# Transformer block with sigmoid-scan attention, windowed pooling branch, and squared-ReLU MLP

A Trainium2 kernel in Tile, and a series of changes to it. Each change is traced through the code, then its result is given.

The kernel runs one layer in phases: input normalisation with the u and v projections, the q, k and gate projections, attention, then the output mix and the MLP, with most fp32 matmuls made from high and low float32r parts. In `phase_project` each entry of `PAIRS` multiplies a 2x2 block of weights by a 2x2 block of activations with seven half-size products, and yields four outputs: two features by two token halves. For q and k each output passes through a `staged` tile of pool `mx` to `qscr`; for the gates it goes straight to `gscr`. The generator `later` is advanced once per product from the second pair on, and prepares value differences in `sscr` and the pooling windows in `yscr` in tiles of the same pool, whose tags `m0` to `m3` have one slot each. Slots, semaphores and the order of overlapping accesses are derived from the traced code, and a tile's slot is freed after its last access.

## The inputs

The reference program's inputs, by name, type and shape:

~~~text
x: float32 [1, 1024, 1024]
g_pre_mix: float32 [1024]
w_in: float32 [1024, 2048]
w_pool_mix: float32 [4, 128, 128]
pool_scale: float32 [512]
w_br_pool: float32 [512, 1024]
w_br_sb: float32 [512, 1024]
w_gate: float32 [1024, 2048]
b_gate: float32 [2048]
w_out: float32 [1024, 1024]
g_post_mix: float32 [1024]
g_pre_mlp: float32 [1024]
w_up: float32 [1024, 4096]
w_down: float32 [4096, 1024]
g_post_mlp: float32 [1024]
~~~

## The kernel

This version passes the check below. Parts that the changes do not touch are left out, as marked.

~~~python
import contextlib
import itertools
import concourse.bass as bass
import concourse.tile as tile
from concourse import mybir
F32 = mybir.dt.float32
F32R = mybir.dt.float32r
BF16 = mybir.dt.bfloat16
AF = mybir.ActivationFunctionType
ALU = mybir.AluOpType
PSUM = bass.MemoryType.PSUM
DRAM = bass.MemoryType.DRAM
VS = 33
LAG = 4
ROWS = (7, 6, 5, 4, 3, 2, 1, 0)
WS = {7: 7.0, 6: 6.2, 5: 5.4, 4: 4.6, 3: 3.0, 2: 2.2, 1: 1.5, 0: 0.8}
P = 128
H = 512
NK = 8
EPS = 1e-6
TABLES = "natural_log_exp_and_others"
N_U, N_QK, N_V, N_G, N_BR, N_OUT, N_UP, N_DN = 4, 8, 4, 16, 8, 8, 32, 32
O_U = 0
O_QK = O_U + N_U
O_V = O_QK + N_QK
O_G = O_V + N_V
O_BR = O_G + N_G
O_OUT = O_BR + N_BR
O_UP = O_OUT + N_OUT
O_DN = O_UP + N_UP
N_W = O_DN + N_DN
V_PRE_MIX, V_POST_MIX, V_PRE_MLP, V_POST_MLP, V_PSC, V_BG, N_VEC = 0, 8, 16, 24, 32, 36, 52
class Block:
# ... lines 34 to 42 left out
    def prep(self, key, g, cols=None):
        nc = self.nc
        hi = self.wp.tile([P, 1024], F32R, name="whi", tag="whi", bufs=3)
        lo = self.wp.tile([P, 1024], F32R, name="wlo", tag="wlo", bufs=3)
        raw = self.wp.tile([P, 1024], F32, name="wraw", tag="wraw", bufs=2)
# ... lines 48 to 52 left out
    def weights(self, key, ahead=1):
        i = self.order_at[key]
        while self.next_prep <= min(i + ahead, len(self.order) - 1):
            self.prep(*self.order[self.next_prep])
            self.next_prep += 1
        return self.prepped[key]
    @staticmethod
    def pair(i):
        return i, i + 16
    def set_order(self, order):
        self.order = order
        self.order_at = {o[0]: i for i, o in enumerate(order)}
        assert len(self.order_at) == len(order)
    def mm3(self, ps, terms, first=True, last=True):
        nc = self.nc
        n = len(terms)
        for i, (wh, wl, rh, rl) in enumerate(terms):
# ... lines 70 to 75 left out
            self.last_mm = nc.tensor.matmul(ps, wl, rh, start=False, stop=last and i == n - 1).ins
    def dense_steps(self, ps, wt, rhs, c0=0, cn=H):
        wh, wl = wt
        rh, rl = rhs
        for k in range(NK):
            a, b, c = slice(k * P, k * P + P), slice(c0, c0 + cn), (k == 0, k == NK - 1)
            self.mm3(ps, [(wh[:, a], wl[:, a], rh[:, k, b], rl[:, k, b])], *c)
            self.tick()
            yield
    def dense(self, ps, wt, rhs, c0=0, cn=H):
        for _ in self.dense_steps(ps, wt, rhs, c0, cn):
            pass
    def beside(self, gen):
        self.side, self.steps = gen, 0
        self.side_at = next(gen, None)
    def tick(self):
        self.steps += 1
        while self.side_at is not None and self.steps >= self.side_at:
            self.side_at = next(self.side, None)
    def finish_side(self):
        while self.side_at is not None:
            self.side_at = next(self.side, None)
    def rstd(self, ms, pool, tmp, n=H, bufs=2, out=None, b=None):
        nc = self.nc
        y = out if out is not None else pool.tile([P, H], F32, name="ny", tag="ny", bufs=bufs)[:, :n]
        b = b if b is not None else pool.tile([P, H], F32, name="nb", tag=tmp[0], bufs=tmp[1])[:, :n]
# ... lines 102 to 111 left out
    def channel_sum(self, ps, acc, pool, tag, bufs):
        nc = self.nc
        hi, lo = (pool.tile([P, H], F32R, name=f"acc_{n}", tag=tag, bufs=bufs) for n in ("hi", "lo"))
        nc.scalar.copy(hi, acc)
        nc.vector.tensor_sub(lo, acc, hi.bitcast(F32))
        nc.tensor.matmul(ps, self.ones_r, hi, start=True, stop=False)
        nc.tensor.matmul(ps, self.ones_r, lo, start=False, stop=True)
    def build(self):
# ... lines 120 to 130 left out
        cp = tc.alloc_tile_pool(name="const", bufs=1, side="left")
        self.wp = tc.alloc_tile_pool(name="weights", bufs=1, side="left")
        self.big = tc.alloc_tile_pool(name="big", bufs=1, side="left")
        dp = tc.alloc_tile_pool(name="scratch", bufs=1, space=DRAM)
        self.gscr = [dp.tile([P, 1024], F32, name=f"gscr{i}") for i in range(16)]
        self.yscr = [[dp.tile([P, 1024], F32R, name=f"yscr{i}_{j}") for j in range(2)] for i in range(4)]
        self.pscr = [[dp.tile([P, 4, H], F32, name=f"pscr{i}_{j}") for i in range(4)] for j in range(2)]
        self.ascr = [[dp.tile([P, 4, H], F32, name=f"ascr{f}_{h}") for h in range(2)] for f in range(8)]
        self.tscr = [dp.tile([P, 4, H], F32, name=f"tscr{f}") for f in range(4)]
        self.wscr = [[dp.tile([P, 4, 512], F32, name=f"wscr{n}_{q}") for q in range(4)] for n in range(4)]
        self.wsums = self.weight_sums()
        self.uscr = [dp.tile([P, 1024], F32, name=f"uscr{i}") for i in range(4)]
        self.qscr = [[dp.tile([P, 2, 1024], F32, name=f"qscr{i}_{j}") for j in range(4)] for i in range(2)]
        self.vscr = dp.tile([1 + P * NK, H], F32, name="vscr")
        self.sscr = [dp.tile([P, 1024], F32, name=f"sscr{t}") for t in range(NK)]
        self.bscr = [[dp.tile([P, H], F32, name=f"bscr{e}_{h}") for h in range(2)] for e in range(8)]
        self.xscr = [[dp.tile([P, H], F32, name=f"xscr{h}_{e}") for e in range(8)] for h in range(2)]
        self.vt = cp.tile([P, N_VEC], F32, name="vt")
        nc.scalar.preload_act_table_set(TABLES)
        self.ones_r = cp.tile([P, P], F32R, name="ones")
        self.ones = self.ones_r.bitcast(F32)
        self.pad = cp.tile([P, 8], F32, name="pad")
        self.eps = cp.tile([P, 1], F32, name="eps")
        nc.vector.memset(self.eps, EPS)
        self.gn = cp.tile([P, 32], F32, name="gn")
        self.eye = cp.tile([P, P], F32, name="eye")
        self.past = cp.tile([P, 1024], mybir.dt.uint8, name="past")
        self.rcnt = cp.tile([P, 16], F32, name="rcnt")
        self.rp = tc.alloc_tile_pool(name="row", bufs=1, side="left")
        self.rb = [self.rp.tile([P, H], F32, name=f"rb{h}") for h in range(2)]
        self.rcol = cp.tile([P, NK], F32, name="rcol")
        self.vlast = cp.tile([P, 8, NK], F32, name="vlast")
        edge = tc.alloc_tile_pool(name="edge", bufs=1, side="right")
        self.edge = edge.tile([P, 24], F32, name="edge")
        self.dps = tc.alloc_tile_pool(name="att_d", bufs=2, space=PSUM)
        self.zps = tc.alloc_tile_pool(name="att_z", bufs=1, space=PSUM)
        self.mx = tc.alloc_tile_pool(name="mx", bufs=1, side="right")
# ... lines 168 to 177 left out
    def phase_in(self):
        tc, nc = self.tc, self.nc
        kw = dict(side="right", reuse_waits="tile")
        self.tops = tc.alloc_tile_pool(name="tops", bufs=1, side="right")
        early = {
            n: self.tops.tile([P, 4, H], F32, name=f"early_{n}", tag=n) for n in ("t2_hi", "t2_lo", "t4_hi", "t4_lo")
        }
        pa = tc.alloc_tile_pool(name="in_a", bufs=1, side="right")
        parts = {(h, k): pa.tile([P, 2, H], F32, name=f"x{h}_{k}") for h in range(2) for k in range(0, 6 + 2 * (h == 0), 2)}
        parts[1, 6] = self.mx.tile([P, 2, H], F32, name="x1_6", tag="m3")
# ... lines 188 to 191 left out
        def load(h, k, n):
            nc.sync.dma_start(parts[h, k - k % 2][:, k % 2 : k % 2 + n, :], self.x[h][:, k : k + n, :])
        us = []
        for g in range(3):
            if g < 2:
                raw = self.wp.tile([P, 1024], F32, name="wraw", tag="wraw", bufs=2)
            else:
                raw = early["t2_hi"][:, 0:2, :].rearrange("p k n -> p (k n)")
            us.append((
                raw,
                self.wp.tile([P, 1024], F32R, name="whi", tag="whi", bufs=3),
                self.wp.tile([P, 1024], F32R, name="wlo", tag="wlo", bufs=3),
# ... lines 204 to 206 left out
        def load_w(eng, g, a, b):
            return eng.dma_start(us[g][0][:, a:b], self.w[O_U + g][:, a:b])
# ... lines 209 to 236 left out
        nc.gpsimd.memset(past, 1.0)
        nc.gpsimd.affine_select(
            out=past, in_=past, pattern=[[1, 1024]], compare_op=ALU.is_ge, fill=0.0, base=P - 1024,
            channel_multiplier=-1,
        )
        nc.gpsimd.tensor_copy(self.past, past)
        zero = early["t2_lo"][:, 1, :].bitcast(BF16)[:, :H]
        nc.vector.memset(zero, 0.0)
        idle = self.zps.tile([P, H], F32, name="idle", tag="o", bufs=1)
# ... lines 246 to 250 left out
        for h in range(2):
            hi = self.big.tile([P, NK, H], F32R, name=f"hT_hi{h}", tag=f"big_hi{h}")
            lo = self.big.tile([P, NK, H], F32R, name=f"hT_lo{h}", tag=f"big_lo{h}")
            hT.append((hi, lo))
            for k in range(NK):
                g = self.gn[:, k : k + 1]
                nc.scalar.activation(hi[:, k, :], xs[h][k], AF.Copy, scale=g)
                nc.vector.scalar_tensor_tensor(
                    out=lo[:, k, :], in0=xs[h][k], scalar=g, in1=hi[:, k, :].bitcast(F32),
                    op0=ALU.mult, op1=ALU.subtract,
                )
            for k in range(NK):
                sq = next(squares) if k else accs[h]
                nc.scalar.activation(sq, xs[h][k], AF.Square)
                if k:
                    nc.vector.tensor_add(accs[h], accs[h], sq)
        def stats(h):
            ms = self.zps.tile([P, H], F32, name="ms", tag="o", bufs=1)
            nc.tensor.matmul(ms, self.ones, accs[h], start=True, stop=True)
            self.rstd(ms, None, None, out=self.rb[h], b=early["t4_hi"][:, 2 + h, :])
        def columns(h):
            rt = self.zps.tile([P, H], F32, name="rt", tag="o", bufs=1)
            for j in range(4):
                nc.tensor.transpose(rt[:, j * P : j * P + P], self.rb[h][:, j * P : j * P + P], self.eye)
            nc.vector.tensor_copy(
                self.rcol[:, 4 * h : 4 * h + 4].rearrange("p (j o) -> p j o", o=1),
                rt.rearrange("p (j o) -> p j o", o=P)[:, :, 0:1],
            )
        def evac():
            self.turn += 1
            return self.mx.tile([P, H], F32, name="ev", tag=f"m{self.turn % 3}")
        def u_out(g, ps):
            for h, d in ps:
                s = evac()
                nc.vector.tensor_mul(s, d, self.rb[h])
                nc.gpsimd.dma_start(self.uscr[g][:, h * H : h * H + H], s)
        d2 = [self.dps.tile([P, H], F32, name="du", tag="d") for _ in range(2)]
        zu = [self.zps.tile([P, H], F32, name="zu", tag="z", bufs=3) for _ in range(3)]
        zu.append(self.zps.tile([P, H], F32, name="zu", tag="at", bufs=2))
        dst = [d2, zu[:2], zu[2:]]
        gens = [self.dense_steps(dst[g][0], self.weights(("u", g), 0), hT[0]) for g in range(3)]
        for k in range(NK):
            for g in gens:
                next(g)
        for g in gens:
            next(g, None)
        def stats_side():
            yield 2
            stats(0)
            yield 14
            stats(1)
# ... lines 302 to 309 left out
        def v_weights(m):
            raw = self.wp.tile([P, 1024], F32, name="wraw", tag="wraw", bufs=2)
            j, k = m // 2, 2 * (m % 2)
            for grp in range(2):
                nc.sync.dma_start(
                    raw.rearrange("p (k g n) -> p k g n", k=2, g=2)[:, :, grp, :],
                    self.w[O_V + 2 * grp + j][:, k * 256 : k * 256 + 512].rearrange("p (k n) -> p k n", k=2),
                )
            vw[m] = self.split_weights(raw, self.wp, "w", 3)
        for h in range(2):
            d = self.dps.tile([P, H], F32, name="du", tag="d")
# ... lines 321 to 327 left out
        def normed(h, k):
            nc.vector.scalar_tensor_tensor(
                out=xs[h][k], in0=xs[h][k], scalar=self.gn[:, k : k + 1], in1=self.rb[h],
                op0=ALU.mult, op1=ALU.mult,
            )
        def v_out(h, j, d):
            t = 4 * h + j
            s = evac()
            nc.scalar.activation(s, d, AF.Copy, scale=self.rcol[:, t : t + 1])
            nc.gpsimd.dma_start(self.vscr[1 + t * P : 1 + t * P + P, :], s)
        def v_steps(h, order, banks):
            for m in order:
# ... lines 340 to 351 left out
        banks = [self.zps.tile([P, H], F32, name="dv", tag=t, bufs=n) for t, n in (("z", 3),) * 3 + (("at", 2),)]
        gen = v_steps(0, (0, 1, 2, 3), banks)
        v_weights(1)
        for m in range(4):
            if m < 2:
                v_weights(2 + m)
            next(gen)
            for k in range(2 * m, 2 * m + 2):
                normed(0, k)
        next(gen, None)
        b = [self.big.tile([P, NK, H], F32R, name=f"h_{n}0", tag=f"big_{n}0") for n in ("hi", "lo")]
        self.operand("b11", b, 0)
        self.operand("b21", b, 4)
        for k in range(NK):
            self.fill_operand(("b11", "b21")[k // 4], k % 4, xs[0][k])
        for n in ("t2", "t3", "t4"):
            self.operand(n, [self.tops.tile([P, 4, H], F32R, name=f"h{n}_{i}", tag=f"{n}_{i}") for i in ("hi", "lo")])
        self.sw_pools = [self.tops, None]
        banks = [self.dps.tile([P, H], F32, name="dv", tag="d") for _ in range(2)]
        banks += [self.zps.tile([P, H], F32, name="dv", tag=t, bufs=n) for t, n in (("z", 3), ("at", 2))]
# ... lines 372 to 374 left out
        for m in range(4):
            next(gen)
            if m == 0:
                v_weights(0)
            else:
                next(first)
            k = m
            normed(1, k)
# ... lines 383 to 385 left out
            nc.vector.scalar_tensor_tensor(
                out=t2, in0=x00[k], scalar=-1.0, in1=t3, op0=ALU.mult, op1=ALU.subtract
            )
            nc.vector.scalar_tensor_tensor(
                out=t4, in0=t2, scalar=-1.0, in1=x01[k], op0=ALU.mult, op1=ALU.subtract
            )
            nc.vector.tensor_sub(x10[k], x00[k], x10[k])
            for n, t in (("t2", t2), ("t3", t3), ("t4", t4)):
                self.fill_operand(n, k, t)
        next(gen, None)
        for g in range(8):
            nc.gpsimd.dma_start(
                self.vlast[64:128, g, :], self.vscr[P : P * NK + 1 : P, 64 * g : 64 * g + 64].rearrange("i d -> d i")
            )
        self.run(first)
        b = [self.big.tile([P, NK, H], F32R, name=f"h_{n}1", tag=f"big_{n}1") for n in ("hi", "lo")]
# ... lines 402 to 408 left out
    PAIRS = [("q", 0), ("k", 0), ("q", 1), ("k", 1)] + [("g", i) for i in range(8)]
    def sw_granules(self, n):
        a = O_QK if n == 0 else O_G + 4 * (n - 1)
        return a, a + (4 if n == 0 else 8)
    def sw_weights(self, i):
# ... lines 414 to 416 left out
        for g in self.sw_granules(n):
            if next(self.raws) < 2 or self.sw_pools[1] is None:
                t = self.wp.tile([P, 1024], F32, name="wraw", tag="wraw", bufs=2)
            else:
                t = self.sw_pools[1].tile([P, 1024], F32, name="wrawx", tag="wrawx")
            nc.sync.dma_start(t, self.w[g + e])
# ... lines 423 to 439 left out
    def staged(self, shape, dt, name):
        self.turn += 1
        return self.mx.tile(shape, dt, name=name, tag=f"m{self.turn % 2}")
    def result(self, kind, f, h, t, sign):
        nc = self.nc
        c = slice(h * H, h * H + H)
        if kind == "g":
            nc.scalar.activation(t, t, AF.Sigmoid, bias=self.vt[:, V_BG + f : V_BG + f + 1], scale=sign)
            return nc.gpsimd.dma_start(self.gscr[f][:, c], t)
        sc = sign * (0.125 if kind == "q" else 1.0)
        e = self.staged([P, 2, H], F32R, f"{kind}s")
        nc.scalar.activation(e[:, 0, :], t, AF.Copy, scale=sc)
        nc.vector.scalar_tensor_tensor(
            out=e[:, 1, :], in0=t, scalar=sc, in1=e[:, 0, :].bitcast(F32), op0=ALU.mult, op1=ALU.subtract
        )
        return nc.gpsimd.dma_start(self.qscr[kind == "k"][f][:, :, c], e.bitcast(F32))
    def later(self):
        nc = self.nc
        for t in range(NK):
            p = self.mx.tile([P, 2, H], F32, name="vpair", tag="m2")
            for j in range(2):
                nc.sync.dma_start(p[:, j, :], self.vscr[t * P + j : t * P + j + P, :])
            yield
            yield
            e = p[:, 0, :]
            nc.vector.tensor_sub(e, e, p[:, 1, :])
            e = e.rearrange("p (h x) -> p h x", h=8)
            v = self.mx.tile([P, 8, P], F32R, name="vs", tag="m3")
            nc.scalar.copy(v[:, :, 0:64], e)
            nc.vector.tensor_sub(v[:, :, 64:128], e, v[:, :, 0:64].bitcast(F32))
            nc.gpsimd.dma_start(self.sscr[t], v.rearrange("p h x -> p (h x)").bitcast(F32))
            yield
        def whole(n, dt=F32, name="ps"):
            return self.mx.tile([P, 1024], dt, name=name, tag=f"m{n}")
        wm = whole(0)[:, :512].rearrange("p (g n) -> p g n", g=4)
        nc.sync.dma_start(wm, self.wmix)
        wmh, wml = (self.rp.tile([P, 4, P], F32R, name=f"wm{n}", tag=f"rb{n}") for n in range(2))
        nc.scalar.copy(wmh, wm)
        nc.vector.tensor_sub(wml, wm, wmh.bitcast(F32))
        yield
        for g in range(4):
            u = whole(0, name="u")
            nc.sync.dma_start(u, self.uscr[g])
            yield
            yield
            yield
            cur, n = u, 0
            for i in range(g + 1):
                sh = 1 << i
                n = 1 + i % 2
                nxt = whole(n, name="win")
                nc.vector.tensor_add(nxt[:, sh:], cur[:, sh:], cur[:, : 1024 - sh])
                nc.vector.tensor_copy(nxt[:, :sh], cur[:, :sh])
                cur = nxt
                yield
            w = 1 << (g + 1)
            nc.vector.scalar_tensor_tensor(
                out=cur[:, w:], in0=cur[:, w:], scalar=1.0 / w, in1=u[:, w:], op0=ALU.mult, op1=ALU.subtract
            )
            nc.vector.tensor_mul(cur[:, :w], cur[:, :w], self.rcnt[:, :w])
# ... lines 500 to 502 left out
            ph, pq = whole(3 - n, F32R, "ph"), whole(3, F32R, "pq")
            nc.scalar.copy(ph, cur)
            nc.vector.tensor_sub(pq, cur, ph.bitcast(F32))
            yield
            for h in range(2):
                c = slice(h * H, h * H + H)
                d = self.zps.tile([P, H], F32, name="dm", tag="o", bufs=1)
                self.mm3(d, [(wmh[:, g, :], wml[:, g, :], ph[:, c], pq[:, c])])
                nc.scalar.activation(cur[:, c].bitcast(F32R), d, AF.Copy, scale=sc)
                nc.vector.scalar_tensor_tensor(
                    out=u[:, c].bitcast(F32R), in0=d, scalar=sc, in1=cur[:, c], op0=ALU.mult, op1=ALU.subtract
                )
                yield
            for t, scr in zip((cur, u), self.yscr[g]):
                nc.gpsimd.dma_start(scr.bitcast(F32), t)
    def run(self, gen):
        for _ in gen:
            pass
    def phase_project(self):
        tc, nc = self.tc, self.nc
        pw = tc.alloc_tile_pool(name="sw", bufs=1, side="right", reuse_waits="tile")
        self.sw_pools[1] = pw
        def part(name):
            return pw.tile([P, H], F32, name=name, tag=name, bufs=1 + (name == "u"))
        banks = itertools.cycle([(self.dps, "d", 2), (self.zps, "at", 2), (self.zps, "z", 3)])
        bg = self.later()
        nxt = iter(())
        def product(w, at, name):
            pool, tag, n = next(banks)
            d = pool.tile([P, H], F32, name="sw", tag=tag, bufs=n)
            self.half(d, w, at, name)
            next(nxt, None)
            if i > 0:
                next(bg, None)
            return d
        for i, (kind, f1) in enumerate(self.PAIRS):
            f2 = f1 + (8 if kind == "g" else 2)
            w = self.sw[i]
            nxt = self.sw_weights(i + 1) if i + 1 < len(self.PAIRS) else iter(())
            u, c11, v, c22 = (part(n) for n in ("u", "c11", "v", "c22"))
            nc.scalar.copy(u, product(w["a1"], 0, "b11"))
            nc.vector.tensor_add(c11, u, product(w["a1"], 512, "b21"))
            done = self.result(kind, f1, 0, c11, 1.0)
            for _ in range(3):
                with tc.issue_after(done.ins):
                    next(self.wsums, None)
            nc.vector.tensor_add(u, u, product(w["sb"], 0, "t2"))
            nc.vector.tensor_add(v, u, product(w["sa"], 0, "t3"))
# ... lines 551 to 557 left out
            self.result(kind, f1, 1, u, 1.0)
        self.run(bg)
        self.v = [
            self.big.tile([P, 4, 8, P], F32R, name=f"v{i}", tag=f"big_{n}1") for i, n in enumerate(("hi", "lo"))
        ]
        self.y = [self.big.tile([P, 4, 1024], F32R, name=f"y{n}", tag=f"big_{n}0") for n in ("hi", "lo")]
        for i in range(4):
            for t, scr in zip(self.y, self.yscr[i]):
                nc.gpsimd.dma_start(t[:, i, :].bitcast(F32), scr.bitcast(F32))
        for h in range(2):
            self.load_head(h, 0, self.mx)
        pw.release()
        self.tops.release()
        for t in range(NK):
            nc.sync.dma_start(
                self.v[t // 4][:, t % 4].rearrange("p h x -> p (h x)").bitcast(F32), self.sscr[t]
            )
    def load_head(self, h, g, pool=None):
        nc = self.nc
        if pool is None:
            qq = self.qp.tile([P, 2, H], F32R, name="qq", tag="qq", bufs=3)
            k = self.qp.tile([P, 1024], F32R, name="kk", tag="kk", bufs=2)
        else:
            qq = pool.tile([P, 2, H], F32R, name="qq", tag=f"m{2 * h}")
            k = pool.tile([P, 1024], F32R, name="kk", tag=f"m{2 * h + 1}")
# ... lines 583 to 585 left out
        for n in range(2):
            p = slice(64 * n, 64 * n + 64)
            nc.sync.dma_start(qq[p, 0, :].bitcast(F32), sq[:, n, c])
            nc.sync.dma_start(qq[p, 1, :].bitcast(F32), sq[:, 1 - n, c])
            nc.sync.dma_start(k[p, : c.stop].bitcast(F32), sk[:, n, : c.stop])
        self.heads[(h, g)] = (qq, k)
    def att_scores(self, h, i):
# ... lines 593 to 596 left out
        tl = self.tp.tile([P, (j + 5) * P], F32, name="T", tag=f"T{j}", bufs=2)
        tt = slice(j * P, j * P + P)
        past = self.past[:, 1024 - w :]
        low = min(H, w - 2 * P) if w > H else 0
        for c, n in ((low, w - low), (0, low)):
            if n == 0:
                continue
            top = c == low
            cols = slice(c, c + max(256, n))
            z = self.zps.tile([P, H], F32, name="z", tag="z", bufs=3)
            zz = z[:, : max(256, n)]
            m = nc.tensor.matmul(zz, qq[:, 0, tt], k[:, cols], start=True, stop=False)
            if top:
                self.marks.append(m)
            nc.tensor.matmul(zz, qq[:, 1, tt], k[:, cols], start=False, stop=True)
            f = tl[:, c : c + n]
            self.after = nc.scalar.activation(f, z[:, :n], AF.Sigmoid, scale=-1.0)
            nc.vector.tensor_tensor_scan(
                f[:, ::-1], f[:, ::-1], past[:, c : c + n][:, ::-1], 1.0 if top else tl[:, c + n : c + n + 1],
                ALU.mult, ALU.max,
            )
        return tl
    def att_steps(self, h, g, a):
        nc = self.nc
        o = self.zps.tile([P, H], F32, name="o", tag="o", bufs=1)
        for s in range(4 * g + 4):
            r0 = max(0, s - 4 * g)
            at = self.zps.tile([P, H], F32, name="at", tag="at", bufs=2)
            hi = self.tp.tile([P, H], F32R, name="ahi", tag="ahi", bufs=2)
            lo = self.tp.tile([P, H], F32R, name="alo", tag="alo", bufs=2)
            for r in range(r0, 4):
                t = nc.tensor.transpose(at[:, r * P : r * P + P], a[r][:, s * P : s * P + P], self.eye)
            self.marks.append(t)
            self.pump(self.w_out)
            c0, c = min(r0, 2) * P, r0 * P
            if r0 == 3:
                nc.gpsimd.memset(hi[:, c0:c].bitcast(F32), 0.0)
                nc.gpsimd.memset(lo[:, c0:c].bitcast(F32), 0.0)
            nc.scalar.copy(hi[:, c:], at[:, c:])
            nc.vector.tensor_sub(lo[:, c:], at[:, c:], hi[:, c:].bitcast(F32))
            self.att_products()
            self.pending = (h, g, s, o, hi, lo, c0)
            yield
    def att_products(self):
        nc = self.nc
        if self.pending is None:
            return
        h, g, s, o, hi, lo, c0 = self.pending
        self.pending = None
        last = s == 4 * g + 3
        v = self.v[s // 4][:, s % 4, h, :]
        for part in (hi, lo):
            t = nc.tensor.matmul(
                o[:, c0:], v, part[:, c0:], start=s == 0 and part is hi, stop=last and part is lo
            )
        self.marks.append(t)
        if not last:
            return
        b, p = 64 * (h % 2), h // 2
        if h % 2 == 0:
            self.oT = self.sp.tile([P, H], F32, name="oT", tag="oT", bufs=2)
        for c in (0, 256):
            u = self.sp.tile([P, 256], F32, name="ou", tag="ou", bufs=1)
            for j in (0, P):
                i = (g * H + c + j) // P
                nc.scalar.activation(
                    u[64:128, j : j + P], o[64:128, c + j : c + j + P], AF.Identity, bias=self.vlast[64:128, h, i : i + 1]
                )
            nc.vector.tensor_add(self.oT[b : b + 64, c : c + 256], o[0:64, c : c + 256], u[64:128, :])
        if g == 0:
            nc.gpsimd.memset(self.oT[b : b + 64, 0:1], 0.0)
        if h % 2:
            oh, ol = (self.op.tile([P, H], F32R, name=f"o{n}{p}", tag=f"o{n}{p}") for n in "hl")
            nc.scalar.copy(oh, self.oT)
            nc.vector.tensor_sub(ol, self.oT, oh.bitcast(F32))
            self.oo[(p, g)] = (oh, ol)
    def pump(self, share):
        self.credit += share
        while self.credit >= 1.0 and self.queue:
            self.credit -= 1.0
            self.advance()
        if not self.queue:
            self.credit = 0.0
    def advance(self):
        item = self.queue[0]
        next(item[0])
        item[1] -= 1
        if item[1] == 0:
            self.run(item[0])
            self.queue.pop(0)
    def staged_in(self, src):
        t = self.gp.tile([P, H], F32, name="gt", tag="gt", bufs=4)
        self.nc.gpsimd.dma_start(t, src)
        return t
    def job_pool(self, e, h):
# ... lines 692 to 700 left out
        nc.vector.tensor_mul(t, t, d)
        nc.gpsimd.dma_start(self.bscr[e][h], t)
    def job_merge(self, e, h):
        nc = self.nc
# ... lines 705 to 715 left out
        if h not in self.mg:
            self.mg[h] = [
                self.big.tile([P, NK, H], F32R, name=f"mg_{n}{h}", tag=f"big_{n}{h}") for n in ("hi", "lo")
            ]
        hi, lo = self.mg[h]
        nc.scalar.copy(hi[:, e, :], t)
        nc.vector.tensor_sub(lo[:, e, :], t, hi[:, e, :].bitcast(F32))
    def mix_out(self, mix, e, d, acc, first, pool, tag):
        nc = self.nc
        nc.scalar.copy(mix[e], d)
        sq = acc if first else pool.tile([P, H], F32, name="sq", tag=tag, bufs=2)
        nc.scalar.activation(sq, d, AF.Square)
        if not first:
            nc.vector.tensor_add(acc, acc, sq)
    def job_out(self, e):
        if e == 0:
            self.mix0 = []
            for i in range(4):
                t = self.mx.tile([P, 2, H], F32, name=f"mix0_{i}", tag=f"m{i}")
                self.mix0 += [t[:, 0, :], t[:, 1, :]]
            self.rb = [self.rp.tile([P, H], F32, name=f"rb{h}", tag=f"rb{h}") for h in range(2)]
# ... lines 737 to 740 left out
    def phase_attention(self):
        tc, nc = self.tc, self.nc
        kw = dict(side="right", reuse_waits="tile")
        self.op = tc.alloc_tile_pool(name="oo", bufs=1, **kw)
        self.gp = tc.alloc_tile_pool(name="gt", bufs=1, **kw)
        self.qp = tc.alloc_tile_pool(name="qk", bufs=1, **kw)
        self.tp = tc.alloc_tile_pool(name="att", bufs=1, **kw)
        self.sp = tc.alloc_tile_pool(name="att_s", bufs=1, **kw)
        self.oo, self.mg = {}, {}
        self.bank = lambda: self.dps.tile([P, H], F32, name="dbr", tag="d")
# ... lines 751 to 757 left out
        for g in range(2):
# ... lines 759 to 762 left out
            n = sum(f[1] for f in self.queue)
            cost = {i: 0.25 * max(2, i + 1) / 2 for i in rows}
            step = 0.9
            total = 8 * (sum(cost.values()) + step * (4 * g + 4))
# ... lines 767 to 772 left out
            for h in range(8):
                a = {}
                for i in rows:
                    a[i] = self.att_scores(h, i)
                    self.pump(rate * cost[i])
                    if out is not None:
                        for _ in range(2 if g and h else 1):
                            next(out, None)
                if out is not None:
                    self.run(out)
# ... lines 783 to 799 left out
    def bank(self):
        self.banks += 1
        pool, n = (self.dps, 2) if self.banks % 7 < 2 else (self.ps, 5)
        return pool.tile([P, H], F32, name="d", tag="d", bufs=n)
    def phase_post(self):
        tc, nc = self.tc, self.nc
        self.ps = tc.alloc_tile_pool(name="ps", bufs=5, space=PSUM, reuse_waits="tile")
        self.banks = 1
        self.ps.tile([P, H], F32, name="ms", tag="ms", bufs=1)
# ... lines 809 to 814 left out
        self.hp = tc.alloc_tile_pool(name="h2", bufs=1, side="right", reuse_waits="tile")
        self.sum0 = tc.alloc_tile_pool(name="sum0", bufs=1, side="right", reuse_waits="tile")
        ch = tc.alloc_tile_pool(name="chain", bufs=1, side="right", reuse_waits="tile")
        self.ch = ch
        self.op7 = {}
        mix1 = [ch.tile([P, 4, H], F32, name=f"mix1_{i}") for i in range(2)]
# ... lines 821 to 823 left out
        acc = ch.tile([P, H], F32, name="acc", bufs=1)
# ... lines 825 to 835 left out
    def operand(self, name, t=None, at=0):
        if t is None:
            t = [self.hp.tile([P, 4, H], F32R, name=f"{name}_{n}") for n in ("hi", "lo")]
        self.op7[name] = tuple(x[:, at : at + 4, :] for x in t)
    def fill_operand(self, name, k, src):
        nc = self.nc
        hi, lo = (x[:, k, :] for x in self.op7[name])
        nc.scalar.copy(hi, src)
        return nc.vector.tensor_sub(lo, src, hi.bitcast(F32)).ins
    def chain(self, ch, h, mix, acc):
        nc = self.nc
        xr = []
        for i, n in enumerate(("hi", "lo")):
            t = self.hp.tile([P, 4, H], F32, name=f"xr{h}_{n}", tag=f"t4_{n}")
# ... lines 850 to 852 left out
        tmp = self.hp.tile([P, 4, H], F32, name=f"tmp{h}", tag="t3_hi")
        yield 3
        ms = self.ps.tile([P, H], F32, name="ms", tag="ms", bufs=1)
# ... lines 856 to 860 left out
        acc2 = ch.tile([P, H], F32, name="acc2", bufs=1)
# ... lines 862 to 876 left out
        ms = self.ps.tile([P, H], F32, name="ms", tag="ms", bufs=1)
# ... lines 878 to 882 left out
        def norm(e):
            m = mix[e]
            nc.vector.scalar_tensor_tensor(
                out=m, in0=m, scalar=self.gn[:, V_PRE_MLP + e : V_PRE_MLP + e + 1], in1=self.rb[h],
                op0=ALU.mult, op1=ALU.mult,
            )
            return m
        t = [self.big.tile([P, NK, H], F32R, name=f"b{h}_{n}", tag=f"big_{n}{h}") for n in ("hi", "lo")]
# ... lines 891 to 902 left out
        for c in ("t2", "t3", "t4"):
            self.operand(c, [self.hp.tile([P, 4, H], F32R, name=f"{c}_{n}", tag=f"{c}_{n}") for n in ("hi", "lo")])
# ... lines 905 to 919 left out
    def half(self, ps, wt, at, name, start=True, stop=True):
        wh, wl = wt
        oh, ol = self.op7[name]
        for k in range(4):
            a = slice(at + k * P, at + k * P + P)
            self.mm3(ps, [(wh[:, a], wl[:, a], oh[:, k, :], ol[:, k, :])], start and k == 0, stop and k == 3)
            self.tick()
    def pair_raw(self, i):
        raw = []
        big = self.big.tile([P, 4, 1024], F32, name="braw", tag="big_lo0") if i % 2 else None
        for j, f in enumerate(self.pair(i)):
            t = big[:, j, :] if i % 2 else self.wp.tile([P, 1024], F32, name="wraw", tag="wraw", bufs=2)
            self.nc.sync.dma_start(t, self.w[O_UP + f])
            raw += [t[:, :512], t[:, 512:]]
        return raw
    def split_weights(self, src, pool, tag, bufs, room=1024):
        nc = self.nc
        n = src.shape[-1]
        hi = pool.tile([P, room], F32R, name=f"{tag}hi", tag=f"{tag}hi", bufs=bufs)[:, :n]
        lo = pool.tile([P, room], F32R, name=f"{tag}lo", tag=f"{tag}lo", bufs=bufs)[:, :n]
        nc.scalar.copy(hi, src)
        nc.vector.tensor_sub(lo, src, hi.bitcast(F32))
        return hi, lo
    def pair_b(self, raw, sums, *where):
        nc = self.nc
        a11, a12, a21, a22 = raw
        s2, s4 = sums[:, :512], sums[:, 512:]
        nc.vector.tensor_add(s2, a21, a22)
        nc.vector.tensor_add(s2, a11, s2)
        nc.vector.tensor_add(s4, a12, s2)
        return self.split_weights(sums, *where)
    def pair_a(self, raw, sums, *where):
        nc = self.nc
        a11, a12, a21, a22 = raw
        nc.vector.tensor_add(sums[:, :512], a11, a21)
        nc.vector.tensor_add(sums[:, 512:], a21, a22)
        return self.split_weights(sums, *where)
    def pair_weights(self, i):
        raw = self.pair_raw(i)
        sums = [self.sum0.tile([P, 1024], F32, name="sums", tag="sums", bufs=2) for _ in range(2)]
        return {
            "sb": self.pair_b(raw, sums[0], self.mp, "s", 2),
            "sa": self.pair_a(raw, sums[1], self.wp, "w", 3),
            "a22": self.split_weights(raw[3], self.wp, "w", 3),
        }
    def phase_mlp(self):
        tc, nc = self.tc, self.nc
        def act_out(f, h, t, src):
            nc.scalar.activation(t, src, AF.Relu)
            nc.scalar.activation(t, t, AF.Square)
            nc.gpsimd.dma_start(self.ascr[f // 4][h][:, f % 4, :], t)
        for n, (i, j) in enumerate([(0, 0), (1, 0), (0, 1), (1, 1)] + [(i, j) for i in range(2, 16) for j in range(2)]):
# ... lines 972 to 974 left out
            t = self.ch.tile([P, H], F32, name="p1", tag="p1", bufs=3)
            nc.scalar.copy(t, d)
            nc.sync.dma_start(self.pscr[j][i // 4][:, i % 4, :], t)
            if n == 29:
                raw = self.pair_raw(0)
                sums = [self.sum0.tile([P, 1024], F32, name="sums", tag="sums", bufs=2) for _ in range(2)]
# ... lines 981 to 985 left out
        self.mp = mp = tc.alloc_tile_pool(name="up", bufs=1, side="right", reuse_waits="tile")
        def buf(name):
            return mp.tile([P, H], F32, name=name, tag="a", bufs=8)
        def quarter(i):
            if i == 16:
                return None
            t = self.mx.tile([P, 2, H], F32, name="u", tag=f"m{i % 4}")
            t = [t[:, 0, :], t[:, 1, :]]
            for j in range(2):
                nc.sync.dma_start(t[j], self.pscr[j][i // 4][:, i % 4, :])
            return t
# ... lines 997 to 1002 left out
            def product(wt, at, name):
                d = self.bank()
                self.half(d, wt, at, name)
                return d
# ... lines 1007 to 1031 left out
    def dn_w(self, i, j, q):
        c = 2 * j + q // 2
        g = self.w[O_DN + 8 * c + 4 * i : O_DN + 8 * c + 4 * i + 4]
        return g[:, :, 512 * (q % 2) : 512 * (q % 2) + 512].rearrange("e p n -> p e n")
# ... lines 1036 to 1048 left out
    def down(self):
        tc, nc = self.tc, self.nc
        mp = tc.alloc_tile_pool(name="mlp", bufs=1, side="right", reuse_waits="tile")
        slots = []
        for n in ("hi0", "lo0", "hi1", "lo1"):
            t = self.big.tile([P, 2, 2048], F32, name=f"slots_{n}", tag=f"big_{n}")
            slots.append((t[:, 0, :].rearrange("p (e n) -> p e n", e=4), t[:, 1, :].rearrange("p (k n) -> p k n", k=4)))
        pairs = [mp.tile([P, 2, H], F32, name=f"ff0_{e}") for e in range(4)]
        ff = [[pairs[e // 2][:, e % 2, :] for e in range(8)], [mp.tile([P, H], F32, name=f"ff1_{e}") for e in range(8)]]
        accs = [mp.tile([P, H], F32, name=f"acc{h}") for h in range(2)]
        for tag, n in (("r", 4), ("xr", 3)):
            mp.tile([P, H], F32, name=tag, tag=tag, bufs=n)
        turn = itertools.count()
        def after(i):
            return tc.issue_after(i) if i else contextlib.nullcontext()
        loaded = [None]
        def load_in(out, src):
            with after(loaded[0]):
                loaded[0] = nc.sync.dma_start(out, src).ins
        def ext_b(src, u):
            pool, tag = ((self.wp, "wraw"), (mp, "ext_b"))[next(turn) % 2]
            t = pool.tile([P, 1024], F32, name="ext_b", tag=tag, bufs=2).rearrange("p (k n) -> p k n", k=2)
            load_in(t, src[u // 2][:, 2 * (u % 2) : 2 * (u % 2) + 2, :])
            return t
        def split(w, b, last):
# ... lines 1074 to 1076 left out
            for src, pool, tag, bufs, shape in ((w, *wpool, "p (e n) -> p e n"), (b, *bpool, "p (k n) -> p k n")):
                n = src.shape[1]
                hi, lo = (
                    pool.tile([P, 1024], F32R, name=f"{tag}{c}", tag=f"{tag}{c}", bufs=bufs).rearrange(shape, **{shape[3]: n})
# ... lines 1081 to 1089 left out
        def sub(out, a, b, op=nc.vector.tensor_sub):
            with after(last_split[1]):
                op(out, a, b)
# ... lines 1093 to 1095 left out
        def slot(u):
            return slots[u // 2][1][:, 2 * (u % 2) : 2 * (u % 2) + 2, :]
        def first(u):
            load_in(slot(u), b11[u // 2][:, 2 * (u % 2) : 2 * (u % 2) + 2, :])
            return slot(u)
        def change(op, src):
            def f(u):
                sub(slot(u), slot(u), ext_b(src, u), op)
                return slot(u)
            return f
        def minus(u):
            t = ext_b(b21, u)
            sub(t, t, slot(u))
            return t
        def operands(f, u):
            w, b = sources[f]
            t = slots[u // 2][0]
            if u % 2 == 0:
                load_in(t, w[u // 2])
            return split(t[:, :, 256 * (u % 2) : 256 * (u % 2) + 256], b(u), (f, u) == steps[-1])
# ... lines 1116 to 1130 left out
        def total(h, e):
            first = sums[h] == 0
            sums[h] += 1
            sq = accs[h] if first else mp.tile([P, H], F32, name="sq", tag="r", bufs=4)
            nc.scalar.activation(sq, ff[h][e], AF.Square)
            if sums[h] == 8:
                last[h] = sq
            elif not first:
                nc.vector.tensor_add(accs[h], accs[h], sq)
        def e1(e, d):
            nc.scalar.copy(ff[0][e], d)
        def e5(e, d):
            nc.vector.tensor_add(ff[1][e], ff[0][e], d)
        def e7(e, d):
            nc.vector.tensor_sub(ff[0][4 + e], d, ff[0][e])
            nc.vector.tensor_sub(ff[1][4 + e], d, ff[1][e])
        def e6(e, d):
            nc.vector.tensor_sub(ff[1][e], ff[1][e], d)
            nc.vector.tensor_add(ff[0][4 + e], ff[0][4 + e], d)
            nc.vector.tensor_add(ff[1][4 + e], ff[1][4 + e], d)
            total(1, 4 + e)
        def e3(e, d):
            nc.vector.tensor_add(ff[1][e], ff[1][e], d)
            total(1, e)
        def e4(e, d):
            nc.vector.tensor_add(ff[0][4 + e], ff[0][4 + e], d)
            total(0, 4 + e)
        def e2(e, d):
            nc.vector.tensor_add(ff[0][e], ff[0][e], d)
        def residual(h, e):
            t = mp.tile([P, H], F32, name="xr", tag="xr", bufs=3)
            nc.gpsimd.dma_start(t, self.xscr[h][e])
            return t
        def norm(h, x1, gap, c=slice(0, H), behind=(None, None), last_part=False):
            at = gap
            yield at
            ms = self.ps.tile([P, H], F32, name="ms", tag="ms", bufs=1)[:, c]
# ... lines 1168 to 1209 left out
        def last_tokens(c, ops, side):
            n = c.stop - c.start
            squares = []
            def gain(e):
                f = ff[0][e][:, c]
                nc.scalar.activation(f, f, AF.Copy, scale=self.gn[:, V_POST_MLP + e : V_POST_MLP + e + 1])
            for e in range(4):
# ... lines 1217 to 1225 left out
                sq = mp.tile([P, H], F32, name="sq", tag="r", bufs=4)[:, :n]
# ... lines 1227 to 1277 left out
    def tiles(w, n):
        k, e = w.shape
        return w.reshape(k // P, P, e // n, n).transpose(2, 1, 0, 3).reshape(e // n, P, -1)
# ... lines 1281 to 1300 left out
def kernel(**inputs):
# ... lines 1302 to 1305 left out
    args = {
        n: nc.dram_tensor(n, t.shape, mybir.dt.from_np(t.dtype), kind="ExternalInput").ap() for n, t in arrays.items()
    }
    args["out"] = nc.dram_tensor("out", (2, 8, P, H), F32, kind="ExternalOutput").ap()
# ... lines 1310 to 1314 left out
~~~

## The check

Each version is built for the chip and then run in the instruction-level simulator with its race detector on. The run must end, and the outputs must be finite and agree with the reference within bounds. A version can fail by a data race (a PSUM bank conflict among them), a semaphore race, a deadlock, NaN or inf, wrong values, a read of memory that it has not written, or a refusal by the build. The simulator fills memory that was never written with NaN and refuses most reads of bytes that still belong to an earlier tile. Tile gives a tile its slot at its first write; tiles of one tag take their slots in the order in which the code first writes them, while other ready work may be reordered; a deadlock over slots is found when the kernel is built.

## Change 1, to the kernel above

~~~diff
--- before.py
+++ after.py
@@ -439,7 +439,7 @@
         w["sa"] = self.split_weights(r2, self.wp, "w", 3)
     def staged(self, shape, dt, name):
         self.turn += 1
-        return self.mx.tile(shape, dt, name=name, tag=f"m{self.turn % 2}")
+        return self.mx.tile(shape, dt, name=name, tag=f"m{self.turn % 4}")
     def result(self, kind, f, h, t, sign):
         nc = self.nc
         c = slice(h * H, h * H + H)
@@ -455,11 +455,15 @@
         return nc.gpsimd.dma_start(self.qscr[kind == "k"][f][:, :, c], e.bitcast(F32))
     def later(self):
         nc = self.nc
-        for t in range(NK):
-            p = self.mx.tile([P, 2, H], F32, name="vpair", tag="m2")
+        def pair(t):
+            p = self.staged([P, 2, H], F32, "vpair")
             for j in range(2):
                 nc.sync.dma_start(p[:, j, :], self.vscr[t * P + j : t * P + j + P, :])
-            yield
+            return p
+        nxt = pair(0)
+        yield
+        for t in range(NK):
+            p, nxt = nxt, pair(t + 1) if t + 1 < NK else None
             yield
             e = p[:, 0, :]
             nc.vector.tensor_sub(e, e, p[:, 1, :])
~~~

The change lets `staged` rotate over tags `m0` to `m3` and has `later` load each `vpair` through it one iteration ahead, with fewer yields, while `vs` stays on `m3`. Two things are to be checked: whether no `vs` or `result` tile is first written on a prefetched `vpair`'s tag before that pair's last read, and whether the `whole` tiles stay clear of the remaining `staged` calls.

`bg` moves one step per product from ("k", 0) on, seven per pair. Step 1 loads `pair(0)`, step 2t loads `pair(t)`, and step 2t + 3 writes the `vs` of t. In ("k", 0) the `staged` calls begin `pair(0)`, `pair(1)`, the `c11` result, `pair(2)`: turns y, y + 1, y + 2, y + 3. Four loads and four results after y, ("q", 1) opens with `pair(4)` at y + 8, its `c11` result at y + 9 and `pair(5)` at y + 10. Modulo 4 these loads cover y, y + 1, y + 3 and y + 2, so one `vpair` lies on `m3`, whatever `turn` starts from.

`vs` is fixed on `m3`, one slot. If that `vpair` is number t, the `vs` of t - 1 comes behind it and waits for the slot. The `vpair` frees it only after the copy into the `vs` of t, which stands on `m3` behind the `vs` of t - 1. For t = 0 its own `vs` waits directly. The circle is closed.

The `whole` tiles start at step 18, later in the code than this circle.

Verdict: it deadlocks.

Result: the version deadlocked.

~~~text
DeadlockException: Deadlock detected!
Tile v0_2882 (needed by I-2912, InstDMACopy from kernel.py::576) is waiting for a slot of tag 'big_hi1' of pool 'big' (bufs=1); all of that tag's slots are held by h_hi1_1008.
Tile qs_1474 (needed by I-1475, InstActivation from kernel.py::451) is waiting for a slot of tag 'm1' of pool 'mx' (bufs=1); all of that tag's slots are held by vpair_1374.
Tile qs_1518 (needed by I-1519, InstActivation from kernel.py::451) is waiting for a slot of tag 'm0' of pool 'mx' (bufs=1); all of that tag's slots are held by vpair_1469.
Tile sw_1763 (needed by I-1764, InstMatmult from kernel.py::74) is waiting for a slot of tag 'at' of pool 'att_z' (bufs=2); all of that tag's slots are held by sw_1625, sw_1690.
[cut]
~~~

## Change 2, to the kernel above

~~~diff
--- before.py
+++ after.py
@@ -464,7 +464,7 @@
             e = p[:, 0, :]
             nc.vector.tensor_sub(e, e, p[:, 1, :])
             e = e.rearrange("p (h x) -> p h x", h=8)
-            v = self.mx.tile([P, 8, P], F32R, name="vs", tag="m3")
+            v = self.staged([P, 8, P], F32R, "vs")
             nc.scalar.copy(v[:, :, 0:64], e)
             nc.vector.tensor_sub(v[:, :, 64:128], e, v[:, :, 0:64].bitcast(F32))
             nc.gpsimd.dma_start(self.sscr[t], v.rearrange("p h x -> p (h x)").bitcast(F32))
~~~

The change takes the `vs` tile in `later` from `staged`, which alternates between `m0` and `m1`, instead of from the fixed tag `m3`. Two things are to be checked: whether every access to a `vs` or `result` tile is issued before the next tile of its tag is first written, and whether the `whole` tiles on `m0` and `m1` begin only after the last `staged` tile.

`result` issues `nc.scalar.activation(e[:, 0, :], t, AF.Copy, scale=sc)`, the `scalar_tensor_tensor` and the store of its staged tile in one call. `later` issues `nc.scalar.copy(v[:, :, 0:64], e)`, the `tensor_sub` and the store of `vs` before its next `yield`. So every tile on `m0` or `m1` has its last access in the code before the next `staged` call. The `vpair` that `vs` is computed from stays on `m2`, and `self.turn % 2` never gives `m2`, so `vs` cannot wait for its own source. Each slot wait points to work earlier in the code, whatever `turn` starts from.

The loop has 8 iterations of 3 yields, 24 steps. `bg` moves seven times in each of ("k", 0), ("q", 1) and ("k", 1), 21 steps, so step 25, with `wm = whole(0)`, falls in ("g", 0). There `result` returns at its `self.gscr[f]` store and never reaches `staged`. The last `vs` is at step 24. The `whole` tiles on `m0` and `m1` therefore begin behind finished staged tiles.

Verdict: it passes the check.

Result: the version passed the check.

## Change 3, to the kernel above

~~~diff
--- before.py
+++ after.py
@@ -439,7 +439,7 @@
         w["sa"] = self.split_weights(r2, self.wp, "w", 3)
     def staged(self, shape, dt, name):
         self.turn += 1
-        return self.mx.tile(shape, dt, name=name, tag=f"m{self.turn % 2}")
+        return self.mx.tile(shape, dt, name=name, tag=f"m{self.turn % 4}")
     def result(self, kind, f, h, t, sign):
         nc = self.nc
         c = slice(h * H, h * H + H)
~~~

The change makes `staged` rotate over the four tags `m0` to `m3` instead of two, while `later` keeps `vpair` on `m2` and `vs` on `m3`. Two things are to be checked: whether no `staged` tile is first written on `m2` between a `vpair`'s loads and its last read, and whether `staged` tiles on `m3` have all their accesses issued before the next `vs` is written.

Each `vpair` is loaded on `m2` at step 3t + 1 of `bg` and read at step 3t + 3, so a `result` staged on `m2` can stand between. Its `nc.scalar.activation(e[:, 0, :], t, AF.Copy, scale=sc)` then waits for the slot. The reads it waits for need the two sync loads and a `vs` slot on `m3`; none touches a result tile, and ready work may run ahead of the waiting activation. In front of `vs` on `m3` there can be a result of the same pair, but none of the next pair: the spans from load to read that cross into another q or k pair are steps 7 to 9 and 13 to 15, and their `vs` comes in that pair's second or first product, ahead of its `c11` result. The four outputs of a pair have four `part` tiles, and `result` only reads its part for q and k, so that tile does not wait for the one on `m2`. The chain ends there and no circle forms.

On `m3`, `result` issues its activation, `scalar_tensor_tensor` and store in one call, and `vs` has its three accesses before the next `yield`. Every `m3` tile is finished in the code before the next is written. The first `whole` comes at step 25; ("k", 0), ("q", 1) and ("k", 1) take 21 steps, and gate results never call `staged`.

Verdict: it passes the check.

Result: the version passed the check.

## Change 4, to the kernel above

~~~diff
--- before.py
+++ after.py
@@ -611,10 +611,8 @@
             nc.tensor.matmul(zz, qq[:, 1, tt], k[:, cols], start=False, stop=True)
             f = tl[:, c : c + n]
             self.after = nc.scalar.activation(f, z[:, :n], AF.Sigmoid, scale=-1.0)
-            nc.vector.tensor_tensor_scan(
-                f[:, ::-1], f[:, ::-1], past[:, c : c + n][:, ::-1], 1.0 if top else tl[:, c + n : c + n + 1],
-                ALU.mult, ALU.max,
-            )
+        f = tl[:, :w]
+        nc.vector.tensor_tensor_scan(f[:, ::-1], f[:, ::-1], past[:, ::-1], 1.0, ALU.mult, ALU.max)
         return tl
     def att_steps(self, h, g, a):
         nc = self.nc
@@ -631,7 +629,7 @@
             c0, c = min(r0, 2) * P, r0 * P
             if r0 == 3:
                 nc.gpsimd.memset(hi[:, c0:c].bitcast(F32), 0.0)
-                nc.gpsimd.memset(lo[:, c0:c].bitcast(F32), 0.0)
+                zeroed = nc.gpsimd.memset(lo[:, c0:c].bitcast(F32), 0.0)
             nc.scalar.copy(hi[:, c:], at[:, c:])
             nc.vector.tensor_sub(lo[:, c:], at[:, c:], hi[:, c:].bitcast(F32))
             self.att_products()
~~~

The change replaces the scan per column chunk in `att_scores` with one scan over `tl[:, :w]` after the loop, and names a memset result `zeroed`. Two things are to be checked: whether the single scan carries across `low` the value formerly passed through `tl[:, c + n : c + n + 1]`, and whether `past` and the Sigmoid outputs cover exactly the `w` columns scanned.

The loop runs over `((low, w - low), (0, low))`, so columns `low` to `w - 1` come first and columns 0 to `low - 1` second. Each old scan went right to left through `[:, ::-1]`. The first started from 1.0 and ended at column `low`. The second, with c = 0 and n = `low`, started from `tl[:, c + n : c + n + 1]`, which is that column. One reversed scan of `tl[:, :w]` from 1.0 reaches column `low` with the same F32 state and multiplies it into column `low - 1`, so the carry is kept. With `low` = 0 there was a single scan already.

The Sigmoid outputs `f = tl[:, c : c + n]` have `w - low` and `low` columns, together `w`, with no gap or overlap. `past` is `self.past[:, 1024 - w :]`, again `w` columns. The scan stands after the loop and overlaps both written ranges of `tl`, so it is ordered behind both activations. The transposes in `att_steps` read the tile behind the scan. The name `zeroed` alters no instruction.

Verdict: it passes the check.

Result: the version passed the check.

## Change 5, on top of change 3

~~~diff
--- before.py
+++ after.py
@@ -455,16 +455,20 @@
         return nc.gpsimd.dma_start(self.qscr[kind == "k"][f][:, :, c], e.bitcast(F32))
     def later(self):
         nc = self.nc
-        for t in range(NK):
-            p = self.mx.tile([P, 2, H], F32, name="vpair", tag="m2")
+        def pair(t):
+            p = self.staged([P, 2, H], F32, "vpair")
             for j in range(2):
                 nc.sync.dma_start(p[:, j, :], self.vscr[t * P + j : t * P + j + P, :])
-            yield
+            return p
+        nxt = pair(0)
+        yield
+        for t in range(NK):
+            p, nxt = nxt, pair(t + 1) if t + 1 < NK else None
             yield
             e = p[:, 0, :]
             nc.vector.tensor_sub(e, e, p[:, 1, :])
             e = e.rearrange("p (h x) -> p h x", h=8)
-            v = self.mx.tile([P, 8, P], F32R, name="vs", tag="m3")
+            v = self.staged([P, 8, P], F32R, "vs")
             nc.scalar.copy(v[:, :, 0:64], e)
             nc.vector.tensor_sub(v[:, :, 64:128], e, v[:, :, 0:64].bitcast(F32))
             nc.gpsimd.dma_start(self.sscr[t], v.rearrange("p h x -> p (h x)").bitcast(F32))
~~~

The change makes `later` load each `vpair` one iteration ahead, takes both `vpair` and `vs` from the four-tag `staged`, and shortens its sequence of yields. Two things are to be checked: whether a prefetched `vpair` gets its last read before any `vs` or `result` tile is first written on its tag, and whether `whole` tiles held across yields share no tag with a `staged` tile written meanwhile.

`self.turn % 4` gives every fourth `staged` call the same tag, and each `mx` tag has one slot. `bg` first moves in ("k", 0), one step per product: `pair(0)`, then `pair(1)`, then after the `c11` result the `vs` of t = 0, then `pair(2)`, then at the fifth product the `vs` of t = 1. No second output of the pair is complete before its fifth product. Counted from `pair(1)`, the calls are result, `vs`, `vpair`, `vs`, so the `vs` of t = 1 is the fourth and takes the tag of the `vpair` of t = 1.

That `vpair` is freed only after `nc.scalar.copy(v[:, :, 0:64], e)` and the following `tensor_sub` have read it. Both write into that `vs`, which gets no slot until the `vpair` is freed. Two tiles must be live on one slot, and the circle is closed whatever value `turn` starts from.

The `whole` tiles start at step 18, the fourth product of ("k", 1), while results of that pair are still to come. That stands later in the code than the circle, which already stops the build.

Verdict: it deadlocks.

Result: the version deadlocked.

~~~text
DeadlockException: Deadlock detected!
Tile ks_1322 (needed by I-1323, InstActivation from kernel.py::451) is waiting for a slot of tag 'm1' of pool 'mx' (bufs=1); all of that tag's slots are held by vpair_1273.
Tile vs_1295 (needed by I-1296, InstTensorCopy from kernel.py::472) is waiting for a slot of tag 'm2' of pool 'mx' (bufs=1); all of that tag's slots are held by vpair_1223.
Tile v_1351 (needed by I-1451, InstTensorTensor from kernel.py::554) is waiting for a slot of tag 'v' (without tag= or offset=, a tile's tag is its name) of pool 'sw' (bufs=1); all of that tag's slots are held by v_1178.
Tile vpair_1374 (needed by I-1375, InstDMACopy from kernel.py::461) is waiting for a slot of tag 'm0' of pool 'mx' (bufs=1); all of that tag's slots are held by vpair_1318.
[cut]
~~~

## Change 6, on top of change 3

~~~diff
--- before.py
+++ after.py
@@ -464,7 +464,7 @@
             e = p[:, 0, :]
             nc.vector.tensor_sub(e, e, p[:, 1, :])
             e = e.rearrange("p (h x) -> p h x", h=8)
-            v = self.mx.tile([P, 8, P], F32R, name="vs", tag="m3")
+            v = self.staged([P, 8, P], F32R, "vs")
             nc.scalar.copy(v[:, :, 0:64], e)
             nc.vector.tensor_sub(v[:, :, 64:128], e, v[:, :, 0:64].bitcast(F32))
             nc.gpsimd.dma_start(self.sscr[t], v.rearrange("p h x -> p (h x)").bitcast(F32))
~~~

The change takes `vs` in `later` from the four-tag `staged` rotation instead of fixed tag `m3`, leaving `vpair` on `m2`. Two things are to be checked: whether `vs` never receives `m2` while the `vpair` it is computed from still has reads to come, and whether no `staged` tile from `result` is first written on `m2` during the yields between a `vpair`'s loads and its reads.

`vs` of t is written at step 3t + 3 of `bg`; a pair has seven steps and, for q and k, four results. Let z be the turn of the `c11` result of ("k", 0). The `vs` of t = 0 follows at z + 1. Three results and one `vs` later, t = 2 comes at z + 6, in the second product of ("q", 1). Four results and one `vs` bring t = 4 to z + 12, in the first product of ("k", 1). Four results and two `vs` bring t = 7 to z + 19, in ("g", 0). Modulo 4 these are z + 1, z + 2, z and z + 3, so one `vs` gets `m2` whatever `turn` starts from.

At that t the `vpair` holds the only `m2` slot. Its last reads are `nc.scalar.copy(v[:, :, 0:64], e)` and the `tensor_sub` after it, which write into this `vs`. `vs` waits for the slot, and the slot waits for writes into `vs`: the circle is closed.

A result staged on `m2` between loads and reads would only queue behind the `vpair`; the circle needs no such tile.

Verdict: it deadlocks.

Result: the version deadlocked.

~~~text
DeadlockException: Deadlock detected!
Tile vs_1248 (needed by I-1249, InstTensorCopy from kernel.py::468) is waiting for a slot of tag 'm2' of pool 'mx' (bufs=1); all of that tag's slots are held by vpair_1201.
Tile u_1503 (needed by I-1533, InstTensorCopy from kernel.py::543) is waiting for a slot of tag 'u' (without tag= or offset=, a tile's tag is its name) of pool 'sw' (bufs=2); all of that tag's slots are held by u_1176, u_1341.
Tile wraw_1843 (needed by I-1844, InstDMACopy from kernel.py::422) is waiting for a slot of tag 'wraw' (without tag= or offset=, a tile's tag is its name) of pool 'weights' (bufs=2); all of that tag's slots are held by wraw_1687, wraw_1841.
[cut]
~~~
